# Hybrid block with adaptive norm, S5 scan, GLU and second recurrent layer

A Trainium2 kernel in Tile, and a series of changes to it. Each change is traced through the code, then its result is given.

The kernel normalizes and modulates the input, then streams forty weight units through the tensor engine, most of them while a seventeen-pass loop runs the sixteen steps of an S5 scan. Each fp32 operand of those units is split into a high and a low `F32R` tile, and three matmuls form the product. The generator `units()` yields between groups of matmuls, and `fill(n)` places those groups between the stages of the S5 steps; PE and DVE keep the written order inside the loop. Weights pass through the two-slot tags `wraw`, `whi` and `wlo`, and S5 tiles rotate through the tags of `s5`. Dependencies recorded on each tile, DRAM tiles such as `wd` and `yd` included, become the semaphore waits that order the engines and DMAs.

## The inputs

The reference program's inputs, by name, type and shape:

~~~text
x: float32 [1, 512, 1024]
c: float32 [1, 1024]
ada_w: float32 [2, 1024, 3072]
ada_b: float32 [2, 3072]
norm_w: float32 [2, 1024]
s5_w_in: float32 [1, 1024, 4096]
s5_lambda_re: float32 [1, 128, 64]
s5_lambda_im: float32 [1, 128, 64]
s5_log_dt: float32 [1, 128]
s5_b_re: float32 [1, 128, 64, 16]
s5_b_im: float32 [1, 128, 64, 16]
s5_c_re: float32 [1, 128, 16, 64]
s5_c_im: float32 [1, 128, 16, 64]
s5_d: float32 [1, 2048]
s5_w_glu: float32 [1, 2048, 2048]
s5_w_out: float32 [1, 2048, 1024]
gdn_w_in: float32 [1, 1024, 6160]
gdn_conv_w: float32 [1, 4, 4096]
gdn_a_log: float32 [1, 8]
gdn_dt_bias: float32 [1, 8]
gdn_norm_w: float32 [1, 256]
gdn_w_out: float32 [1, 2048, 1024]
final_norm_w: float32 [1024]
~~~

## The kernel

This version passes the check below. Parts that the changes do not touch are left out, as marked.

~~~python
from contextlib import ExitStack
import math
import numpy as np
import concourse.bass as bass
import concourse.tile as tile
from concourse import mybir
from concourse._compat import with_exitstack
F32 = mybir.dt.float32
F32R = mybir.dt.float32r
U32 = mybir.dt.uint32
AF = mybir.ActivationFunctionType
ALU = mybir.AluOpType
ET = mybir.EngineType
PSUM = bass.MemoryType.PSUM
DRAM = bass.MemoryType.DRAM
P = 128
T = 512
D = 1024
DI = 2048
KT = D // P
EPS = 1e-6
RND = 12582912.0
NF = 3
RPAD = 56
TWO_PI_LO = 6.283185
# ... lines 26 to 34 left out
def hybrid_kernel(ctx: ExitStack, tc: tile.TileContext, a, out, dbg=None):
    nc = tc.nc
    V, S, G, TE, SY = nc.vector, nc.scalar, nc.gpsimd, nc.tensor, nc.sync
    cpool = ctx.enter_context(tc.tile_pool(name="cpool", bufs=1))
    dpool = ctx.enter_context(tc.tile_pool(name="dpool", bufs=1, space=DRAM))
    wst = ctx.enter_context(tc.tile_pool(name="wst", bufs=2))
    rpad = ctx.enter_context(tc.tile_pool(name="rpad", bufs=1, side="right"))
    rpad.tile([P, RPAD], F32, name="rpad")
    cst = cpool.tile([P, 514], F32, name="cst")
# ... lines 44 to 48 left out
    mods = cpool.tile([P, 48], F32, name="mods")
    adab = cpool.tile([P, 48], F32, name="adab")
    nw = cpool.tile([P, 24], F32, name="nw")
    cact = cpool.tile([P, D], F32, name="cact")
    mhalf = cpool.tile([P, 4], F32, name="mhalf")
    V.memset(mhalf, -0.5)
    one1 = cpool.tile([P, P], F32, name="one1")
    V.memset(one1, 1.0)
    cols = cpool.tile([P, 4], F32, name="cols")
# ... lines 58 to 62 left out
    def load_raw(src, n=1024):
        raw = wst.tile([P, 1024], F32, tag="wraw", name="wraw", bufs=2)
        load_raw.last = SY.dma_start(raw[:, 0:n], src).ins
        return raw[:, 0:n]
    def split(src, hi, lo):
        i = S.copy(hi, src).ins
        V.tensor_tensor(out=lo, in0=src, in1=hi.bitcast(F32), op=ALU.subtract)
        return i
    def split_w(raw, n=1024):
        hi = wst.tile([P, 1024], F32R, tag="whi", name="whi")
        lo = wst.tile([P, 1024], F32R, tag="wlo", name="wlo")
        split(raw, hi[:, 0:n], lo[:, 0:n])
        return hi, lo
    def load_w(src, n=1024):
        return split_w(load_raw(src, n), n)
    def mm3(ps, whi, wlo, xhi, xlo, start, stop):
        TE.matmul(ps, whi, xhi, start=start, stop=False)
        TE.matmul(ps, whi, xlo, start=False, stop=False)
        TE.matmul(ps, wlo, xhi, start=False, stop=stop)
    def ada_load(n, pool, bufs):
        aw = pool.tile([P, D], F32, tag="adaw", name="adaw", bufs=bufs)
        SY.dma_start(aw, a["adaw"][n])
        return aw
    def ada_acc(n, aw):
        return V.scalar_tensor_tensor(out=aw, in0=aw, scalar=1.0, in1=cact, op0=ALU.mult, op1=ALU.mult,
                                      accum_out=mods[:, n:n + 1]).ins
    def ada_late(n, pool):
        with tc.issue_after(load_raw.last):
            ada_acc(n, ada_load(n, pool, 2))
    def ada_fix(lo, n):
        V.tensor_tensor(out=mods[:, lo:lo + n], in0=mods[:, lo:lo + n], in1=adab[:, lo:lo + n], op=ALU.add)
    def scale_cols(l, k, n=1):
        c = l * 24 + 8 + k
        V.scalar_tensor_tensor(out=acol[:, l * 8 + k:l * 8 + k + n], in0=mods[:, c:c + n], scalar=1.0,
                               in1=nw[:, l * 8 + k:l * 8 + k + n], op0=ALU.add, op1=ALU.mult)
    def col_sums(sq, n, pc, start, stop):
        for c in range(n):
            TE.matmul(pc[:, c:c + 1], sq[:, c * P:(c + 1) * P], one1[:, 0:1], start=start and c == 0,
                      stop=stop and c == n - 1)
    def rstd_col(parts, n, pool, pc, after=None):
        for i, sq in enumerate(parts):
            col_sums(sq, n, pc, i == 0, i == len(parts) - 1)
        rc = pool.tile([P, 4], F32, tag="rc", name="rc", bufs=2)
# ... lines 106 to 109 left out
    def rstd_row(rc, n, pb):
        for c in range(n):
            TE.matmul(pb[:, c * P:(c + 1) * P], rc[:, c:c + 1].to_broadcast([P, P]), ident, start=(c == 0), stop=(c == n - 1))
    def norm_tile(x_k, rstd, ac, bc, hi, lo, pool, n=T):
        t = pool.tile([P, n], F32, tag="nt", name="nt", bufs=2)
        V.tensor_tensor(out=t[:, 0:n], in0=x_k, in1=rstd, op=ALU.mult)
        h = pool.tile([P, n], F32, tag="nh", name="nh", bufs=2)
# ... lines 117 to 119 left out
    ud = dpool.tile([16, P, T], F32, name="ud")
    yd = [dpool.tile([P, T], F32, name=f"yd{i}") for i in range(16)]
    szd = dpool.tile([16, P, T], F32, name="szd")
    x1d = dpool.tile([KT, P, T], F32, name="x1d")
    wd = dpool.tile([3, 4, 2, 64, 64], F32, name="wd")
    acol = cpool.tile([P, 16], F32, name="acol")
    ptx = ExitStack()
    partp = ptx.enter_context(tc.tile_pool(name="partp", bufs=1, reuse_waits="tile"))
    part = {}
    def slot(m, dtype=F32):
        part[m] = partp.tile([P, T], dtype, tag=f"p{m}", name=f"p{m}")
        return part[m]
    sB = ExitStack()
    hB = ExitStack()
    hp = hB.enter_context(tc.tile_pool(name="hp", bufs=1, side="right"))
    hhi = [hp.tile([P, T], F32R, name=f"hhi{k}") for k in range(KT)]
    hlo = [hp.tile([P, T], F32R, name=f"hlo{k}") for k in range(KT)]
    sp = sB.enter_context(tc.tile_pool(name="sp", bufs=1))
    t4 = sp.tile([P, 64], F32, name="t4")
    r4 = sp.tile([P, 64], F32, name="r4")
    pw = sp.tile([P, 64, 3, 4], F32, name="pw")
    qT = sp.tile([P, 3, 64], F32, name="qT")
    up = sB.enter_context(tc.tile_pool(name="up", bufs=2))
    def put_u(i, ps):
        u = up.tile([P, T], F32, tag="u", name="u")
        S.copy(u, ps)
        SY.dma_start(ud[i], u)
    def s5_params():
        used = [T, -1]
        def tmp(w=P):
            if used[0] + w > T:
                used[:] = [0, used[1] + 1]
                slot(used[1])
            used[0] += w
            return part[used[1]][:, used[0] - w:used[0]]
        def tmp2(c=2):
            return tmp(c * P).rearrange("p (c n) -> p c n", c=c)
# ... lines 157 to 186 left out
        V.tensor_scalar(out=nr, in0=av[:, 0, :], scalar1=1.0, scalar2=None, op0=ALU.subtract)
        vq = tmp2()
        V.tensor_tensor(out=vq[:, 0, :], in0=nr, in1=lre, op=ALU.mult)
        V.tensor_tensor(out=t1, in0=av[:, 1, :], in1=lim, op=ALU.mult)
        V.tensor_tensor(out=vq[:, 0, :], in0=vq[:, 0, :], in1=t1, op=ALU.add)
        V.tensor_tensor(out=vq[:, 1, :], in0=av[:, 1, :], in1=lre, op=ALU.mult)
        V.tensor_tensor(out=t1, in0=nr, in1=lim, op=ALU.mult)
        V.tensor_tensor(out=vq[:, 1, :], in0=vq[:, 1, :], in1=t1, op=ALU.subtract)
        for c in range(2):
            V.tensor_tensor(out=vq[:, c, :], in0=vq[:, c, :], in1=den, op=ALU.mult)
        V.tensor_copy(qT[:, 0, :], vq[:, 0, 64:P])
        V.tensor_scalar(out=qT[:, 1, :], in0=vq[:, 0, 64:P], scalar1=-1.0, scalar2=None, op0=ALU.mult)
        V.tensor_copy(qT[:, 2, :], vq[:, 1, 64:P])
        V.memset(vq[:, 0, 64:P], 1.0)
        V.memset(vq[:, 1, 64:P], 0.0)
        V.tensor_copy(pw[:, :, 0:2, 0].rearrange("p q c -> p c q"), vq[:, :, 64:P])
        V.memset(pw[:, :, 2, 0], -1.0)
        ta = tmp2()
        tb = tmp2()
        for e in range(1, 5):
            v2 = tmp2(3)
            V.tensor_tensor(out=ta, in0=vq[:, 0:2], in1=av[:, 0:1, :].to_broadcast([P, 2, P]), op=ALU.mult)
            V.tensor_tensor(out=tb, in0=vq[:, 0:2], in1=av[:, 1:2, :].to_broadcast([P, 2, P]), op=ALU.mult)
            V.tensor_tensor(out=v2[:, 0, :], in0=ta[:, 0, :], in1=tb[:, 1, :], op=ALU.subtract)
            V.tensor_tensor(out=v2[:, 1, :], in0=ta[:, 1, :], in1=tb[:, 0, :], op=ALU.add)
            V.tensor_scalar(out=v2[:, 2, 0:64], in0=v2[:, 1, 0:64], scalar1=-1.0, scalar2=None, op0=ALU.mult)
            vq = v2
            G.dma_start(wd[:, 4 - e].rearrange("c g q n -> (g q) c n"), vq[:, :, 0:64])
            if e < 4:
                V.tensor_copy(pw[:, :, 0:2, e].rearrange("p q c -> p c q"), vq[:, 0:2, 64:P])
                V.tensor_scalar(out=pw[:, :, 2, e], in0=vq[:, 0, 64:P], scalar1=-1.0, scalar2=None, op0=ALU.mult)
    with tc.tile_pool(name="xa", bufs=1, side="right") as xa, tc.tile_pool(name="psA", bufs=1, space=PSUM) as psA:
        x_sb = xa.tile([P, KT, T], F32, name="x_sb")
        xv = a["xp"].rearrange("(k p) t -> p k t", p=P)
        crow = xa.tile([1, D], F32, name="crow")
        one_row = xa.tile([1, P], F32, name="one_row")
# ... lines 223 to 229 left out
        acc = [psA.tile([P, T], F32, tag=f"acc{m}", name=f"acc{m}") for m in range(6)]
        pc = psA.tile([P, T], F32, tag="acc6", name="pc")
        pb = psA.tile([P, T], F32, tag="acc7", name="pb")
        def warm(rhs, n=1):
            for _ in range(n):
                TE.matmul(acc[5][:, 0:rhs.shape[-1]], one1, rhs, start=True, stop=True)
        def loads(k):
            return ada_load(k, xa, 5), ada_load(8 + k, xa, 5), load_raw(a["wina"][k])
        def fix2(k):
            V.tensor_tensor(out=mods[:, k:k + 9:8], in0=mods[:, k:k + 9:8], in1=adab[:, k:k + 9:8], op=ALU.add)
        def mod_cols(k, aw0, aw1):
            ada_acc(k, aw0)
            ada_acc(8 + k, aw1)
            fix2(k)
            scale_cols(0, k)
        def norm_nt(k, rstd):
            t = xa.tile([P, T], F32, tag="nt", name="nt", bufs=2)
            V.tensor_tensor(out=t, in0=x_sb[:, k, :], in1=rstd, op=ALU.mult)
            return t, xa.tile([P, T], F32, tag="nh", name="nh", bufs=2)
        def norm_hi(k, th):
            for o in (hhi[k], th[1]):
                S.activation(out=o, in_=th[0], func=AF.Identity, scale=acol[:, k:k + 1], bias=mods[:, k:k + 1])
        def norm_lo(k, th):
            return V.tensor_tensor(out=hlo[k], in0=th[1], in1=hhi[k].bitcast(F32), op=ALU.subtract).ins
        def get_w(k):
            w = [wst.tile([P, 1024], F32R, tag=t, name=t) for t in ("whi", "wlo")]
            S.copy(w[0], ld[k][2])
            return w
        ld = {0: loads(0)}
        with tc.high_priority(), tc.manual_schedule(engines={ET.PE, ET.DVE, ET.Activation}):
            sqs = [xa.tile([P, T], F32, name=f"sq{k}") for k in range(KT)]
            def silu(q):
                S.activation(out=cact[:, q * T:(q + 1) * T], in_=acc[q], func=AF.Silu)
            def sq(k):
                S.activation(out=sqs[k], in_=x_sb[:, k, :], func=AF.Square)
            def add(i, j):
                V.tensor_tensor(out=sqs[i], in0=sqs[i], in1=sqs[j], op=ALU.add)
# ... lines 267 to 290 left out
            rc = xa.tile([P, 64], F32, name="rc0")[:, 0:4]
# ... lines 292 to 297 left out
            rs = xa.tile([P, T], F32, name="rs")
            acc += [psA.tile([P, T], F32, tag=f"acc{m}", name=f"acc{m}") for m in (6, 7)]
            for k in range(KT):
                t = norm_nt(k, rs if k else pb)
                norm_hi(k, t)
                if k == 0:
# ... lines 304 to 309 left out
                if k == KT - 1:
                    mod_cols.last = lo
                for i, (wp, x) in enumerate(((w[0], hhi), (w[1], hhi), (w[0], hlo))):
                    for m in range(8):
                        TE.matmul(acc[m], wp[:, m * P:(m + 1) * P], x[k], start=k == 0 and i == 0,
                                  stop=k == KT - 1 and i == 2)
                if k < KT - 1:
                    ada_acc(9 + k, ld[k + 1][1])
# ... lines 318 to 322 left out
        for m in range(8):
            if m % 2:
                V.tensor_copy(slot(8 + m), acc[m])
            else:
                S.copy(slot(8 + m), acc[m])
            SY.dma_start(ud[m], part[8 + m])
    s5 = sB.enter_context(tc.tile_pool(name="s5", bufs=2, reuse_waits="tile"))
    zz = sB.enter_context(tc.tile_pool(name="zz", bufs=1, reuse_waits="tile"))
    cl = [zz.tile([P, 4, 2, P], F32, name=f"cl{i}") for i in range(2)]
    tl = [zz.tile([P, 4, P], F32, name=f"tl{i}") for i in range(2)]
    st = [zz.tile([P, 2, 4, P + 16], F32, name=f"st{i}") for i in range(2)]
    r4t = [zz.tile([P, 4, P], F32, name=f"r4t{i}") for i in range(2)]
    for t in cl + tl + st + r4t:
        G.memset(t, 0.0)
    pS5 = ExitStack()
    psm = pS5.enter_context(tc.tile_pool(name="psm", bufs=2, space=PSUM, reuse_waits="tile"))
    ps5 = pS5.enter_context(tc.tile_pool(name="ps5", bufs=1, space=PSUM, reuse_waits="tile"))
    def unit_kind(n):
        return n if n < 6 else n + 2 if n < 22 else n - 16
    def unit_src(n):
        return a["winb"][unit_kind(n)] if n < 24 else a["wglu"][2 * (n - 24)]
    raws, pairs, lo_next = {}, {}, [0]
    def get_raw(n):
        if n < 40:
            raws[n] = load_raw(unit_src(n))
    def get_hi(n):
        if n < 40:
            pairs[n] = [wst.tile([P, 1024], F32R, tag=t, name=t) for t in ("whi", "wlo")]
            S.copy(pairs[n][0], raws[n])
    def next_lo():
        n = lo_next[0]
        if n in pairs:
            hi, lo = pairs[n]
            V.tensor_tensor(out=lo, in0=raws.pop(n), in1=hi.bitcast(F32), op=ALU.subtract)
            get_raw(n + 2)
            lo_next[0] += 1
    def gelu_a(ks):
        for k in ks:
            gelu_a.last = S.activation(out=part[8 + k], in_=part[8 + k], func=AF.Gelu_apprx_tanh).ins
    yAx = ExitStack()
    yA = []
    def split_hi(k):
        S.copy(yA[0][k], part[8 + k])
    def split_lo(k):
        V.tensor_tensor(out=yA[1][k], in0=part[8 + k], in1=yA[0][k].bitcast(F32), op=ALU.subtract)
    ends = []
    def unit_end():
        for n, ps in ends:
            get_hi(n + 2)
            if n < 24 and unit_kind(n) < 8:
                put_u(8 + unit_kind(n), ps)
            elif n < 24:
                z = up.tile([P, T], F32, tag="u", name="z")
                S.activation(out=z, in_=ps, func=AF.Silu)
                SY.dma_start(szd[unit_kind(n) - 8], z)
            else:
                S.copy(slot(n - 24), ps)
        ends.clear()
    def half_pool(x, nm):
        p = x.enter_context(tc.tile_pool(name=nm + "p", bufs=1, side="right", reuse_waits="tile"))
        return [[p.tile([P, T], F32R, name=f"{nm}{q}{k}") for k in range(8)] for q in ("hi", "lo")]
    def unit(n):
        ps = psm.tile([P, T], F32, tag="mm", name="ps_mm" if n < 24 else "ps_gh")
        whi, wlo = pairs.pop(n)
        xh, xl = (hhi, hlo) if n < 24 else yA
        for k in range(KT):
            mm3(ps, whi[:, k * P:(k + 1) * P], wlo[:, k * P:(k + 1) * P], xh[k], xl[k],
                k == 0, k == KT - 1)
            if k == 3:
                next_lo()
            if k < KT - 1:
                yield
        ends.append((n, ps))
        if n != 23:
            unit_end()
        yield
    def first_pair(n):
        hB.close()
        yA.extend(half_pool(yAx, "yA"))
        with tc.high_priority(300):
            for k in range(4):
                split_hi(k)
            unit_end()
            for k in range(4, 8):
                split_hi(k)
        ps = [psm.tile([P, T], F32, tag="mm", name="ps_gh") for _ in range(2)]
        seq = [(j, q, 0, k) for j in range(2) for k in range(KT) for q in range(2)]
        seq += [(j, 0, 1, k) for j in range(2) for k in range(KT)]
        for i, (j, q, x, k) in enumerate(seq):
            TE.matmul(ps[j], pairs[n + j][q][:, k * P:(k + 1) * P], yA[x][k], start=x + q + k == 0, stop=x == 1 and k == KT - 1)
            if x == 1 and k == KT - 1:
                ends.append((n + j, ps[j]))
                pairs.pop(n + j)
            if i == 3:
                next_lo()
            elif i % 3 == 2:
                if 5 < i < 30:
                    split_lo(i // 3 - 2)
                if i == 41:
                    unit_end()
                if i == 44:
                    next_lo()
                if i == 47:
                    unit_end()
                yield
    def units():
        for n in range(40):
            if n == 24:
                yield from first_pair(n)
            elif n != 25:
                yield from unit(n)
    us = units()
    def fill(n):
        for _ in range(n):
            next(us, None)
    def flat(x):
        return x.rearrange("p q b -> p (q b)")
    class Step:
        def __init__(self, i):
            self.i, self.par, self.q4 = i, i % 2, slice(4 * (i % 4), 4 * (i % 4) + 4)
    steps = [Step(i) for i in range(16)]
    quad = {}
    def s5_quad(n):
        cC = s5.tile([P, 2, 16, 16], F32, tag="cC", name="cC")
        bT = s5.tile([P, 3, 16, 16], F32, tag="bT", name="bT", bufs=1)
        dm = s5.tile([P, 16, 16], F32, tag="dm", name="dm")
        bb = s5.tile([P, 2, 16, 16], F32, tag="bb", name="bb")
        ns = slice(16 * n, 16 * n + 16)
        SY.dma_start(cC, a["cC"].rearrange("p (c g m) -> p c g m", c=2, m=16)[:, :, ns, :])
        SY.dma_start(bT, a["bT"].rearrange("p (c g m) -> p c g m", c=3, m=16)[:, :, ns, :])
        SY.dma_start(dm, a["dm"].rearrange("p (g m) -> p g m", m=16)[:, ns, :])
        quad[n] = cC, dm, bb, bT
    def s5_quad_b(n):
        cC, dm, bb, bT = quad[n]
        ns = slice(16 * n, 16 * n + 16)
        ys = [s5.tile([P, 2, 16, 16], F32, tag=f"y{i}", name=f"y{i}", bufs=1) for i in range(2)]
        V.tensor_tensor(out=ys[0], in0=bT[:, 0:2], in1=qT[:, 0:2, ns].unsqueeze(3).to_broadcast([P, 2, 16, 16]), op=ALU.mult)
        V.tensor_tensor(out=ys[1], in0=bT[:, 1:3],
                        in1=qT[:, 2:3, ns].unsqueeze(3).to_broadcast([P, 2, 16, 16]), op=ALU.mult)
        V.tensor_tensor(out=bb, in0=ys[0], in1=ys[1], op=ALU.subtract)
    def s5_wt(s, q):
        s.wt = s5.tile([P, 3, 256], F32, tag="wt", name="wt", bufs=1)
        for c, src in enumerate((0, 2, 1)):
            q.dma_start(s.wt[:, c, :], wd[src].rearrange("j g q n -> (j g) (q n)")[:, 256 * s.i:256 * s.i + 256]
                        .unsqueeze(1).to_broadcast([8, 16, 256]))
    def s5_load(i):
        s = steps[i]
        s.bB = s5.tile([P, 3, 256], F32, tag="bB", name="bB")
        SY.dma_start(s.bB, a["bB"].rearrange("p (c n) -> p c n", c=3)[:, :, 256 * i:256 * i + 256])
        s.U = s5.tile([P, 4, P], F32, tag="U", name="U", bufs=3)
        for j in range(4):
            SY.dma_start(s.U[32 * j:32 * j + 32], ud[i].rearrange("(q r) (j b) -> j r q b", r=32, j=4)[j])
        return s
    def s5_angle(s):
        s.tau = s5.tile([P, 4, P], F32, tag="tau", name="tau", bufs=1)
        s.kr = s5.tile([P, 4, P], F32, tag="kr", name="kr", bufs=1)
        for q in range(4):
            S.activation(out=s.tau[:, q, :], in_=iota, func=AF.Copy, scale=t4[:, 4 * s.i + q:4 * s.i + q + 1])
        S.activation(out=s.kr, in_=s.tau, func=AF.Identity, bias=rnd_c)
    def s5_frac(s):
        V.scalar_tensor_tensor(out=s.tau, in0=s.kr, scalar=RND, in1=s.tau, op0=ALU.subtract, op1=ALU.subtract)
    def s5_sincos(s):
        s.tc = s5.tile([P, 4, P], F32, tag="tcos", name="tcos")
        s.ts = s5.tile([P, 4, P], F32, tag="tsin", name="tsin")
        S.activation(out=s.ts, in_=s.tau, func=AF.Sin, scale=-TWO_PI_LO)
        S.activation(out=s.kr, in_=s.tau, func=AF.Abs)
        return S.activation(out=s.tc, in_=s.kr, func=AF.Sin, scale=-TWO_PI_LO, bias=hpi_c).ins
    def s5_side(s):
        qs = slice(4 * s.i, 4 * s.i + 4)
        S.copy(r4t[s.par][:, :, 1:P], r4[:, qs].unsqueeze(2).to_broadcast([P, 4, P - 1]))
        S.copy(st[s.par][:, :, :, P:], quad[s.i // 4][2][:, :, s.q4, :])
    def s5_bl(s):
        ta = s5.tile([P, 2, 256], F32, tag="ta", name="ta", bufs=1)
        tb = s5.tile([P, 2, 256], F32, tag="tb", name="tb", bufs=1)
        V.tensor_tensor(out=ta, in0=s.bB[:, 0:2, :], in1=s.wt[:, 0:1, :].to_broadcast([P, 2, 256]), op=ALU.mult)
        V.tensor_tensor(out=tb, in0=s.bB[:, 1:3, :], in1=s.wt[:, 1:3, :], op=ALU.mult)
        V.tensor_tensor(out=ta, in0=ta, in1=tb, op=ALU.add)
        s.bl = s5.tile([P, 2, 4, 2, 64], F32, tag="bl", name="bl")
        s.ta = ta
    def s5_mask(s):
        for g in range(2):
            S.activation(out=s.bl[:, :, :, g, :], in_=s.ta.rearrange("p c (q n) -> p c q n", n=64), func=AF.Copy,
                         scale=gmask[g])
    def s5_ca(s):
        cC = quad[s.i // 4][0]
        qs = slice(4 * s.i, 4 * s.i + 4)
        pwv = pw[:, qs].rearrange("p q c e -> p q (c e)")
        sh = [P, 4, 8, 16]
        xs = s5.tile(sh, F32, tag="xs", name="xs", bufs=1)
        xt = s5.tile(sh, F32, tag="xt", name="xt", bufs=1)
        for x, c in ((xs, 0), (xt, 1)):
            V.tensor_tensor(out=x, in0=cC[:, c, s.q4, :].unsqueeze(2).to_broadcast(sh),
                            in1=pwv[:, :, 4 * c:4 * c + 8].unsqueeze(3).to_broadcast(sh), op=ALU.mult)
        V.tensor_tensor(out=xs, in0=xs, in1=xt, op=ALU.subtract)
        s.xs = xs
    def s5_cl(s):
        for g in range(2):
            r = slice(64 * g, 64 * g + 64)
            S.copy(cl[s.par].rearrange("p q c (e g m) -> p (q c e) g m", e=4, g=2)[r, :, g, :],
                   s.xs[r].rearrange("p q x m -> p (q x) m"))
    def s5_v(s):
        s.psv = ps5.tile([P, 2, 4, P], F32, tag="v", name="ps_v")
        for c in range(2):
            for q in range(4):
                TE.matmul(s.psv[:, c, q, :], s.bl[:, c, q].rearrange("p g n -> p (g n)"), s.U[:, q, :], start=(q == 0),
                          stop=(q == 3))
    def rot(t):
        return t.unsqueeze(1).to_broadcast([P, 2, 4, P])
    def s5_rot(s):
        s.za = s5.tile([P, 2, 4, P], F32, tag="za", name="za")
        s.zb = s5.tile([P, 2, 4, P], F32, tag="zb", name="zb", bufs=1)
        V.tensor_tensor(out=s.za, in0=s.psv, in1=rot(s.tc), op=ALU.mult)
        V.tensor_tensor(out=s.zb, in0=s.psv, in1=rot(s.ts), op=ALU.mult)
    def s5_add(s):
        V.tensor_tensor(out=s.za[:, 0], in0=s.za[:, 0], in1=s.zb[:, 1], op=ALU.add)
        V.tensor_tensor(out=s.za[:, 1], in0=s.za[:, 1], in1=s.zb[:, 0], op=ALU.subtract)
    def s5_scan(s):
        for c in range(2):
            V.tensor_tensor_scan(out=flat(s.zb[:, c]), data0=flat(r4t[s.par]), data1=flat(s.za[:, c]), initial=0.0,
                                 op0=ALU.mult, op1=ALU.add)
    def s5_unrot(s):
        s.zc = s5.tile([P, 2, 4, P], F32, tag="za", name="zc")
        V.tensor_tensor(out=s.zc, in0=s.zb, in1=rot(s.tc), op=ALU.mult)
        V.tensor_tensor(out=s.zb, in0=s.zb, in1=rot(s.ts), op=ALU.mult)
    def s5_state(s):
        o = st[s.par]
        V.tensor_tensor(out=o[:, 0, :, 1:P], in0=s.zc[:, 0, :, 0:P - 1], in1=s.zb[:, 1, :, 0:P - 1], op=ALU.subtract)
        V.scalar_tensor_tensor(out=o[:, 1, :, 1:P], in0=s.zb[:, 0, :, 0:P - 1], scalar=-1.0,
                               in1=s.zc[:, 1, :, 0:P - 1], op0=ALU.mult, op1=ALU.subtract)
    def s5_y(s):
        s.psy = [ps5.tile([P, 2, P + 16], F32, tag="y", name="ps_y", bufs=3) for _ in range(2)]
        for q in range(4):
            for c in range(2):
                TE.matmul(s.psy[q // 2][:, q % 2, :], cl[s.par][:, q, c, :], st[s.par][:, c, q, :],
                          start=(q % 2 == 0 and c == 0), stop=(q % 2 == 1 and c == 1))
    def s5_kin(s):
        dm = quad[s.i // 4][1][:, s.q4, :]
        kc = s5.tile([P, 4, 16], F32, tag="kc", name="kc")
        s.kin = s5.tile([P, 4, P], F32, tag="kin", name="kin", bufs=1)
        for h in range(2):
            V.tensor_tensor(out=kc[:, 2 * h:2 * h + 2, :], in0=s.psy[h][:, :, P:], in1=dm[:, 2 * h:2 * h + 2, :], op=ALU.add)
        for g in range(2):
            S.activation(out=s.kin.rearrange("p q (j g m) -> p q j g m", j=4, g=2)[:, :, :, g, :],
                         in_=kc.unsqueeze(2).to_broadcast([P, 4, 4, 16]), func=AF.Copy, scale=gmask[g])
    def s5_kt(s):
        pkt = ps5.tile([P, 4, P], F32, tag="kt", name="ps_kt")
        for q in range(4):
            TE.transpose(pkt[:, q, :], s.kin[:, q, :], ident)
        for j in range(4):
            r = slice(32 * j, 32 * j + 32)
            S.copy(tl[s.par][r, :, 32 * j:P], pkt[r, :, 0:P - 32 * j])
    def s5_out(s):
        yb = s5.tile([P, 4, P], F32, tag="yb", name="yb")
        for q in range(4):
            TE.matmul(s.psy[q // 2][:, q % 2, 0:P], tl[s.par][:, q, :], s.U[:, q, :], start=False, stop=True,
                      skip_group_check=True)
        for h in range(2):
            S.copy(yb[:, 2 * h:2 * h + 2, :], s.psy[h][:, :, 0:P])
        for j in range(4):
            SY.dma_start(yd[s.i].rearrange("(q r) (j b) -> j r q b", r=32, j=4)[j], yb[32 * j:32 * j + 32])
        if s.i < 8:
            G.dma_start(slot(8 + s.i), yd[s.i])
    get_raw(0)
    get_raw(1)
    get_hi(0)
    next_lo()
    get_hi(1)
    s5_quad(0)
    cur = s5_load(0)
    fill(40)
    with tc.issue_after(mod_cols.last):
        s5_params()
    s5_wt(cur, G)
    s5_quad_b(0)
    s5_bl(cur)
    s5_mask(cur)
    s5_v(cur)
    s5_angle(cur)
    s5_frac(cur)
    s5_sincos(cur)
    s5_side(cur)
    s5_ca(cur)
    s5_angle(steps[1])
    prev = None
    yBx = ExitStack()
    yG_tags = ("tau", "kr", "tcos", "tcos", "tsin", "tsin", "xs", "xt")
    def gelu(t):
        S.activation(out=t, in_=t, func=AF.Gelu_apprx_tanh)
    with tc.manual_schedule(engines={mybir.EngineType.PE, mybir.EngineType.DVE}):
        for i in range(17):
            nxt = steps[i + 1] if i < 15 else None
            if i == 16:
                yG = [s5.tile([P, T], F32, tag=t, name="yG", bufs=2 if t[0] == "t" and len(t) == 4 else 1) for t in yG_tags]
                for k in range(7):
                    SY.dma_start(yG[k], yd[8 + k])
            if nxt:
                s5_wt(nxt, SY)
                s5_load(i + 1)
            if i in (1, 5, 10):
                s5_quad((i + 3) // 4)
            if prev:
                s5_y(prev)
            if cur:
                s5_rot(cur)
            fill(3)
            if prev:
                with tc.high_priority(300) if i == 9 else ExitStack():
                    s5_kin(prev)
            if i == 9:
                s5_angle(steps[10])
            if cur:
                s5_add(cur)
                s5_cl(cur)
            fill(2 - i % 2)
            if prev:
                s5_kt(prev)
            if nxt:
                s5_frac(nxt)
                s5_bl(nxt)
            if i == 16:
                for k in range(7):
                    gelu(yG[k])
            fill(2)
            if nxt:
                s5_mask(nxt)
            if cur:
                s5_scan(cur)
            fill(2)
            if prev:
                s5_out(prev)
            if cur:
                s5_unrot(cur)
            fill(4)
            if nxt:
                last = s5_sincos(nxt)
                s5_side(nxt)
            if i == 8:
                with tc.issue_after(last):
                    gelu_a(range(8))
            if i < 14 and i != 8:
                s5_angle(steps[i + 2])
            if nxt:
                s5_v(nxt)
            if cur:
                s5_state(cur)
            if nxt:
                s5_ca(nxt)
            if i in (1, 5, 10):
                s5_quad_b((i + 3) // 4)
            fill(4)
            if i == 16:
                SY.dma_start(yG[7], yd[15])
                gelu(yG[7])
                yAx.close()
                yBhi, yBlo = half_pool(yBx, "yB")
                with tc.high_priority(300):
                    yb_last = [split(yG[k], yBhi[k], yBlo[k]) for k in range(8)][3]
            prev, cur = cur, nxt
    pS5.close()
    sB.close()
    def glu_half(m, hf, ps, yh, yl):
        with tc.issue_after(yb_last) if m else ExitStack():
            whi, wlo = load_w(a["wglu"][2 * m + hf])
        for k in range(8):
            mm3(ps, whi[:, k * P:(k + 1) * P], wlo[:, k * P:(k + 1) * P], yh[k], yl[k], k == 0, k == 7)
            if k < 7:
                yield
    gHx = ExitStack()
    gHp = gHx.enter_context(tc.tile_pool(name="gHp", bufs=1, reuse_waits="tile"))
    gH = [gHp.tile([P, T], F32R, name=f"gH{k}") for k in range(16)]
    xn = a["xn"].rearrange("(k p) t -> p k t", p=P)
    lx = ExitStack()
    x1p = lx.enter_context(tc.tile_pool(name="x1p", bufs=1, reuse_waits="tile"))
    x1_sb = x1p.tile([P, KT, T], F32, name="x1_sb")
    wbp = lx.enter_context(tc.tile_pool(name="wbp", bufs=1, reuse_waits="tile"))
    wbh = wbp.tile([P, 16, 256], F32R, name="wbh")
    wbl = wbp.tile([P, 16, 256], F32R, name="wbl")
    def load_wb(n):
        raw = load_raw(a["s5o_b"][n]).rearrange("p (k c) -> p k c", k=4)
        split(raw, wbh[:, 4 * n:4 * n + 4, :], wbl[:, 4 * n:4 * n + 4, :])
    pC = ExitStack()
    psg = pC.enter_context(tc.tile_pool(name="psg", bufs=2, space=PSUM, reuse_waits="tile"))
    pso = pC.enter_context(tc.tile_pool(name="pso", bufs=1, space=PSUM, reuse_waits="tile"))
    def bank(n, nm):
        return pso.tile([P, T], F32, tag=f"o{n}", name=nm)
    with tc.tile_pool(name="gp", bufs=2, reuse_waits="tile") as gp:
        acc = [bank(m, f"o{m}") for m in range(6)]
        gs = {}
        def out_a(k, w):
            split(gs.pop(k), gH[k], slot(k, F32R))
            for m in range(6):
                mm3(acc[m], w[0][:, m * P:(m + 1) * P], w[1][:, m * P:(m + 1) * P], gH[k], part[k], k == 0, k == 15)
        for m in range(16):
            ps = psg.tile([P, T], F32, tag="g", name="ps_g")
# ... lines 717 to 720 left out
            yr = gp.tile([P, T], F32, tag="yr", name="yr2", bufs=4)
            zr = gp.tile([P, T], F32, tag="zr", name="zr")
# ... lines 723 to 726 left out
            th = gp.tile([P, T], F32, tag="th", name="th")
# ... lines 728 to 738 left out
        acc2 = [psg.tile([P, T], F32, tag="g", name="ps_ob") for m in range(2)]
        def out_b(m, hf, ks):
            for k in ks:
                ghi, glo = [g[k].rearrange("p (j b) -> p j b", j=4)[:, :, 64 * hf:64 * hf + 64] for g in (gH, part)]
                mm3(acc2[m][:, 256 * hf:256 * hf + 256], wbh[:, k, m * P:(m + 1) * P], wbl[:, k, m * P:(m + 1) * P],
                    ghi, glo, k == 0, k == 15)
# ... lines 745 to 752 left out
    ob = wb_x.enter_context(tc.tile_pool(name="ob", bufs=1, reuse_waits="tile"))
    sacc = ob.tile([P, T], F32, name="sacc")
    def resid(m, ps, hf=None):
# ... lines 756 to 759 left out
        sq = sacc if m == 0 else ob.tile([P, T], F32, tag="sq", name="sq")
# ... lines 761 to 765 left out
    hp2 = hx.enter_context(tc.tile_pool(name="hp2", bufs=1, side="right", reuse_waits="tile"))
    ghi_ = hp2.tile([P, KT, T], F32R, name="g_hhi")
    glo_ = hp2.tile([P, KT, T], F32R, name="g_hlo")
    fwx = ExitStack()
    fw = fwx.enter_context(tc.tile_pool(name="fw", bufs=1, side="right", reuse_waits="tile"))
    fwh = fw.tile([P, 8, NF * P], F32R, name="fwh")
    fwl = fw.tile([P, 8, NF * P], F32R, name="fwl")
    def norm1_col(hf, sq):
        hs = slice(256 * hf, 256 * hf + 256)
        return rstd_col((sacc[:, hs], sq[:, hs]), 2, ob, bank(4, "pc1"))
# ... lines 776 to 820 left out
    NH = 32
    zt = ctx.enter_context(tc.tile_pool(name="ztp", bufs=1, reuse_waits="tile")).tile([P, 16, T], F32, name="zt")
    kx = ExitStack()
    keep = kx.enter_context(tc.tile_pool(name="keep", bufs=1, reuse_waits="tile"))
    kq = keep.tile([P, 8, 2, T], F32, name="kq")
    cw = keep.tile([P, 32, 4], F32, name="cw")
    gcol = keep.tile([P, 18], F32, name="gcol")
    sm = keep.tile([P, 21, NH], F32, name="sm")
    SY.dma_start(cw, a["cw"].rearrange("p (n k) -> p n k", k=4))
    SY.dma_start(gcol, a["gcol"])
    ad_d = dpool.tile([4, NH, 1024], F32, name="ad_d")
    td_d = dpool.tile([2, 4, NH, 1024], F32, name="td_d")
# ... lines 833 to 836 left out
    aq = keep.tile([P, 2, NH, P], F32, name="aq")
    cvx = ExitStack()
    cvp = cvx.enter_context(tc.tile_pool(name="cvp", bufs=2, side="right", reuse_waits="tile"))
    def conv(ps, n, dst):
        ac = cvp.tile([P, T], F32, tag="ac", name="ac")
# ... lines 842 to 847 left out
    def conv_qk(m, ps):
        conv(ps, (m // 2) + 8 * (1 - m % 2), kq[:, m // 2, m % 2, :])
# ... lines 850 to 853 left out
    psm = pj.enter_context(tc.tile_pool(name="psm2", bufs=3, space=PSUM, reuse_waits="tile"))
    ps2 = pj.enter_context(tc.tile_pool(name="ps2", bufs=1, space=PSUM, reuse_waits="tile"))
    gtx = ExitStack()
    gt = gtx.enter_context(tc.tile_pool(name="gt", bufs=2, side="right", reuse_waits="tile"))
    gsp = gt.tile([P, 2, NH], F32, name="gsp", bufs=1)
    c_gtr = gt.tile([P, P], F32R, name="c_gtr", bufs=1)
    V.tensor_copy(c_gtr, c_gt)
    def proj(m, pool=None):
        ps = (pool or psm).tile([P, T], F32, tag="mm", name="ps_mm2")
# ... lines 863 to 867 left out
    def stats(h):
        for w in range(2):
            pt = ps2.tile([P, 4, P], F32, tag="tr", name="ps_tr", bufs=2)
# ... lines 871 to 873 left out
            for n in range(4):
                j = gt.tile([P, P], F32, tag="junk", name="junk")
                S.activation(out=j, in_=pt[:, n, :], func=AF.Square, accum_out=dst[:, n * 8 + h:n * 8 + h + 1])
    def gates():
        raw = gt.tile([P, P], F32, name="lraw", bufs=1)
        SY.dma_start(raw, a["wgl"])
        wl = gt.tile([P, KT, 2, 16], F32R, name="wl", bufs=1)
        split(raw.rearrange("p (k c) -> p k c", c=16), wl[:, :, 0, :], wl[:, :, 1, :])
        ps = psm.tile([P, T], F32, tag="mm", name="ps_lg")
# ... lines 883 to 885 left out
        lgr = gt.tile([32, T], F32, name="lgr", bufs=1)
        V.tensor_copy(lgr, ps[0:32])
        return lgr
    def gates_b(lgr):
        pt = ps2.tile([P, 4, 32], F32, tag="tr", name="ps_lt", bufs=2)
        for n in range(4):
            TE.transpose(pt[:, n, :], lgr[:, n * P:(n + 1) * P], ident[0:32, 0:32])
        lg = gt.tile([P, 4, 16], F32, name="lg", bufs=1)
# ... lines 894 to 902 left out
        ea = gt.tile([P, 8], F32, name="ea", bufs=1)
# ... lines 904 to 914 left out
        grnd = gt.tile([P, NH], F32R, name="grnd", bufs=1)
# ... lines 916 to 918 left out
        pg = ps2.tile([P, 2, NH], F32, tag="tr", name="ps_g2", bufs=2)
# ... lines 920 to 938 left out
    def decay(hh):
        for n in range(4):
            g4 = slice(n * 8 + hh * 4, n * 8 + hh * 4 + 4)
            pd = ps2.tile([P, 4, P], F32, tag=("tr", "kk")[n % 2], name="ps_d", bufs=2)
            for w, e in enumerate((V, G)):
                gu = gt.tile([P, 4, P], F32R, tag=f"gu{w}", name="gu", bufs=1)
# ... lines 945 to 947 left out
            dt = dts[n, hh] = gt.tile([P, 4, P], F32, tag="dt", name="dt", bufs=4)
# ... lines 949 to 951 left out
    def decay_kk(n, hh):
        dt = dts[n, hh]
        for h4 in range(4):
            h = hh * 4 + h4
            nh = n * 8 + h
            pk = ps2.tile([P, 2, P], F32, tag="kk", name="ps_kk", bufs=2)
# ... lines 958 to 966 left out
    DQ = G
# ... lines 968 to 988 left out
    def merge32(st_):
        for g in range(2):
            q0 = 16 * g
            x1 = mx[g].rearrange("p (a b) -> p a b", b=32)
            pm = ps2.tile([P, 16, 32], F32, tag="kk", name="ps_m1", bufs=2)
# ... lines 994 to 1009 left out
    def merge64(st_):
        A, B = slice(0, 64), slice(64, P)
        for g in range(4):
            q0 = 8 * g
            x2 = mx[g].rearrange("p (a b) -> p a b", b=64)
            pm = ps2.tile([P, 8, 64], F32, tag="kk", name="ps_m2", bufs=2)
# ... lines 1016 to 1051 left out
    vt = vx.enter_context(tc.tile_pool(name="vtp", bufs=1, reuse_waits="tile")).tile([P, 4, 8, 2, P], F32, name="vt")
    for m in range(16):
        vs = cvp.tile([P, T], F32, tag="vs", name="vs")
        conv(proj(16 + m), 16 + m, vs)
        pt = ps2.tile([P, 4, P], F32, tag="tr", name="ps_tr", bufs=2)
# ... lines 1057 to 1062 left out
    def z_tile(m, pool=None):
        S.activation(out=zt[:, m, :], in_=proj(32 + m, pool), func=AF.Silu)
# ... lines 1065 to 1074 left out
    rp = rx.enter_context(tc.tile_pool(name="rp", bufs=2, reuse_waits="tile"))
    psm = rx.enter_context(tc.tile_pool(name="psz", bufs=2, space=PSUM, reuse_waits="tile"))
    ps3 = rx.enter_context(tc.tile_pool(name="ps3", bufs=1, space=PSUM, reuse_waits="tile"))
    o_sb = vt
    junk = cact[:, 0:256]
    stt = [rp.tile([P, 256], F32, name=f"st{h}", bufs=1) for h in range(8)]
    live = {}
    def step_a(n, h):
# ... lines 1083 to 1085 left out
        if n > 0:
            pq = live["pq", nh] = ps3.tile([P, 2, 256], F32, tag="pq", name="ps_pq", bufs=2)
# ... lines 1088 to 1090 left out
    def step_b(n, h):
# ... lines 1092 to 1094 left out
        py = ps3.tile([P, 256], F32, tag="py", name="ps_y3")
        TE.matmul(py, aq[:, 0, nh, :], v, start=True, stop=True)
        y = live["y", nh] = rp.tile([P, 256], F32, tag="y", name="y")
        S.copy(y, py)
        if n > 0:
            qs = live["qs", nh] = rp.tile([P, 256], F32, tag="qs", name="qs")
            S.activation(out=qs, in_=live.pop(("pq", nh))[:, 1, :], func=AF.Copy, scale=c_egc[:, nh:nh + 1])
        if n < 3:
            pkd = ps3.tile([P, P], F32, tag="ot", name="ps_kd")
            TE.transpose(pkd, kq[:, h, 0, cs], ident)
            kd = live["kd", nh] = rp.tile([P, P], F32, tag="kd", name="kd")
            S.activation(out=kd, in_=pkd, func=AF.Copy, scale=c_c2[:, nh:nh + 1])
    def step_c(n, h):
# ... lines 1108 to 1110 left out
        if n < 3:
            pS = ps3.tile([P, 256], F32, tag="ps", name="ps_S")
# ... lines 1113 to 1118 left out
        po = ps3.tile([P, 256], F32, tag="po", name="ps_o")
# ... lines 1120 to 1125 left out
    def finish(h):
# ... lines 1127 to 1132 left out
        for w in range(2):
            pot = ps3.tile([P, T], F32, tag=("ps", "ot")[w], name="ps_ot")
# ... lines 1135 to 1138 left out
    def z_parts(ms):
        for m in ms:
            ps = psm.tile([P, T], F32, tag="mm", name="ps_mm2")
# ... lines 1142 to 1150 left out
    zdone = 0
    def fill(n):
        nonlocal zdone
        while zdone < n and next(zs, 0) is None:
            zdone += 1
# ... lines 1156 to 1178 left out
    with tc.tile_pool(name="fg", bufs=1, reuse_waits="tile") as fg, \
            tc.tile_pool(name="fp", bufs=2, reuse_waits="tile") as fp, \
            tc.tile_pool(name="fwp", bufs=1, side="right", reuse_waits="tile") as fwp, \
            tc.tile_pool(name="psf", bufs=1, space=PSUM, reuse_waits="tile") as psf:
        acc2 = [psf.tile([P, T], F32, tag=f"f{m}", name=f"f{m}") for m in (6, 7)]
        acc = [psf.tile([P, T], F32, tag=f"f{m}", name=f"f{m}") for m in range(6)]
        x2 = fp.tile([P, KT, T], F32, name="x2", bufs=1)
        sacc = fp.tile([P, T], F32, name="sacc2", bufs=1)
        def resid2(m, ps, hf=None):
            c = slice(0, T) if hf is None else slice(256 * hf, 256 * hf + 256)
            if hf in (None, 0):
                xr = fp.tile([P, T], F32, tag=f"xs{m % 2}", name="xr2")
# ... lines 1191 to 1194 left out
            sq = sacc if m == 0 else fp.tile([P, T], F32, tag="sq", name="sq")
# ... lines 1196 to 1201 left out
        wbh = fwp.tile([P, 16, 256], F32R, name="vbh")
        wbl = fwp.tile([P, 16, 256], F32R, name="vbl")
        gh = fg.tile([P, 16, T], F32R, name="vgh")
        gl = fg.tile([P, 16, T], F32R, name="vgl")
# ... lines 1206 to 1215 left out
        def out2_b(m, hf, ks):
            hs = slice(256 * hf, 256 * hf + 256)
            for k in ks:
                mm3(acc2[m][:, hs], wbh[:, k, m * P:(m + 1) * P], wbl[:, k, m * P:(m + 1) * P], gh[:, k, hs],
                    gl[:, k, hs], k == 0, k == 15)
        def norm2_col(hf, sq):
            hs = slice(256 * hf, 256 * hf + 256)
            return rstd_col((sacc[:, hs], sq[:, hs]), 2, fp, psf.tile([P, T], F32, tag="f4", name="pc2"))
        def norm2(hf, rc):
            hs = slice(256 * hf, 256 * hf + 256)
            pb = psf.tile([P, T], F32, tag="f5", name="pb2")
# ... lines 1227 to 1291 left out
_OUTS = [((8, 128, 512), "float32")]
def kernel(**inputs):
# ... lines 1294 to 1298 left out
    for name, v in lay.items():
        arrays[f"in_{name}_dram"] = v
        args[name] = nc.dram_tensor(f"in_{name}_dram", v.shape, mybir.dt.from_np(v.dtype), kind="ExternalInput").ap()
    shape, dtype = _OUTS[0]
    out = nc.dram_tensor("out_0_dram", shape, mybir.dt.from_np(np.dtype(dtype)), kind="ExternalOutput").ap()
# ... lines 1304 to 1309 left out
~~~

## The check

Each version is built for the chip and then run in the instruction-level simulator with its race detector on. The run must end, and the outputs must be finite and agree with the reference within bounds. A version can fail by a data race (a PSUM bank conflict among them), a semaphore race, a deadlock, NaN or inf, wrong values, a read of memory that it has not written, or a refusal by the build. The simulator fills memory that was never written with NaN and refuses most reads of bytes that still belong to an earlier tile. Tile gives a tile its slot at its first write; tiles of one tag take their slots in the order in which the code first writes them, while other ready work may be reordered; a deadlock over slots is found when the kernel is built.

## Change 1, to the kernel above

~~~diff
--- before.py
+++ after.py
@@ -211,7 +211,8 @@
             V.tensor_tensor(out=v2[:, 1, :], in0=ta[:, 1, :], in1=tb[:, 0, :], op=ALU.add)
             V.tensor_scalar(out=v2[:, 2, 0:64], in0=v2[:, 1, 0:64], scalar1=-1.0, scalar2=None, op0=ALU.mult)
             vq = v2
-            G.dma_start(wd[:, 4 - e].rearrange("c g q n -> (g q) c n"), vq[:, :, 0:64])
+            for c, src in enumerate((0, 2, 1)):
+                SY.dma_start(wd[c, 4 - e].rearrange("g q n -> (g q) n"), vq[:, src, 0:64])
             if e < 4:
                 V.tensor_copy(pw[:, :, 0:2, e].rearrange("p q c -> p c q"), vq[:, 0:2, 64:P])
                 V.tensor_scalar(out=pw[:, :, 2, e], in0=vq[:, 0, 64:P], scalar1=-1.0, scalar2=None, op0=ALU.mult)
@@ -341,7 +342,7 @@
         return n if n < 6 else n + 2 if n < 22 else n - 16
     def unit_src(n):
         return a["winb"][unit_kind(n)] if n < 24 else a["wglu"][2 * (n - 24)]
-    raws, pairs, lo_next = {}, {}, [0]
+    raws, pairs, lo_within, lo_next = {}, {}, [True], [0]
     def get_raw(n):
         if n < 40:
             raws[n] = load_raw(unit_src(n))
@@ -388,49 +389,17 @@
         for k in range(KT):
             mm3(ps, whi[:, k * P:(k + 1) * P], wlo[:, k * P:(k + 1) * P], xh[k], xl[k],
                 k == 0, k == KT - 1)
-            if k == 3:
+            if k == 3 and lo_within[0]:
                 next_lo()
             if k < KT - 1:
                 yield
         ends.append((n, ps))
-        if n != 23:
+        if lo_within[0]:
             unit_end()
         yield
-    def first_pair(n):
-        hB.close()
-        yA.extend(half_pool(yAx, "yA"))
-        with tc.high_priority(300):
-            for k in range(4):
-                split_hi(k)
-            unit_end()
-            for k in range(4, 8):
-                split_hi(k)
-        ps = [psm.tile([P, T], F32, tag="mm", name="ps_gh") for _ in range(2)]
-        seq = [(j, q, 0, k) for j in range(2) for k in range(KT) for q in range(2)]
-        seq += [(j, 0, 1, k) for j in range(2) for k in range(KT)]
-        for i, (j, q, x, k) in enumerate(seq):
-            TE.matmul(ps[j], pairs[n + j][q][:, k * P:(k + 1) * P], yA[x][k], start=x + q + k == 0, stop=x == 1 and k == KT - 1)
-            if x == 1 and k == KT - 1:
-                ends.append((n + j, ps[j]))
-                pairs.pop(n + j)
-            if i == 3:
-                next_lo()
-            elif i % 3 == 2:
-                if 5 < i < 30:
-                    split_lo(i // 3 - 2)
-                if i == 41:
-                    unit_end()
-                if i == 44:
-                    next_lo()
-                if i == 47:
-                    unit_end()
-                yield
     def units():
         for n in range(40):
-            if n == 24:
-                yield from first_pair(n)
-            elif n != 25:
-                yield from unit(n)
+            yield from unit(n)
     us = units()
     def fill(n):
         for _ in range(n):
@@ -462,8 +431,8 @@
         V.tensor_tensor(out=bb, in0=ys[0], in1=ys[1], op=ALU.subtract)
     def s5_wt(s, q):
         s.wt = s5.tile([P, 3, 256], F32, tag="wt", name="wt", bufs=1)
-        for c, src in enumerate((0, 2, 1)):
-            q.dma_start(s.wt[:, c, :], wd[src].rearrange("j g q n -> (j g) (q n)")[:, 256 * s.i:256 * s.i + 256]
+        for c in range(3):
+            q.dma_start(s.wt[:, c, :], wd[c].rearrange("j g q n -> (j g) (q n)")[:, 256 * s.i:256 * s.i + 256]
                         .unsqueeze(1).to_broadcast([8, 16, 256]))
     def s5_load(i):
         s = steps[i]
@@ -581,7 +550,7 @@
         for j in range(4):
             SY.dma_start(yd[s.i].rearrange("(q r) (j b) -> j r q b", r=32, j=4)[j], yb[32 * j:32 * j + 32])
         if s.i < 8:
-            G.dma_start(slot(8 + s.i), yd[s.i])
+            SY.dma_start(slot(8 + s.i), yd[s.i])
     get_raw(0)
     get_raw(1)
     get_hi(0)
@@ -589,10 +558,10 @@
     get_hi(1)
     s5_quad(0)
     cur = s5_load(0)
-    fill(40)
+    fill(48)
     with tc.issue_after(mod_cols.last):
         s5_params()
-    s5_wt(cur, G)
+    s5_wt(cur, S)
     s5_quad_b(0)
     s5_bl(cur)
     s5_mask(cur)
@@ -608,6 +577,7 @@
     yG_tags = ("tau", "kr", "tcos", "tcos", "tsin", "tsin", "xs", "xt")
     def gelu(t):
         S.activation(out=t, in_=t, func=AF.Gelu_apprx_tanh)
+    lo_within[0] = False
     with tc.manual_schedule(engines={mybir.EngineType.PE, mybir.EngineType.DVE}):
         for i in range(17):
             nxt = steps[i + 1] if i < 15 else None
@@ -624,16 +594,21 @@
                 s5_y(prev)
             if cur:
                 s5_rot(cur)
+            if i == 9:
+                for k in (3, 4, 5):
+                    split_lo(k)
             fill(3)
             if prev:
-                with tc.high_priority(300) if i == 9 else ExitStack():
-                    s5_kin(prev)
-            if i == 9:
-                s5_angle(steps[10])
+                s5_kin(prev)
             if cur:
                 s5_add(cur)
+            if i == 9:
+                for k in (6, 7):
+                    split_lo(k)
+            if cur:
                 s5_cl(cur)
-            fill(2 - i % 2)
+            fill(1)
+            next_lo()
             if prev:
                 s5_kt(prev)
             if nxt:
@@ -648,6 +623,7 @@
             if cur:
                 s5_scan(cur)
             fill(2)
+            unit_end()
             if prev:
                 s5_out(prev)
             if cur:
@@ -659,12 +635,13 @@
             if i == 8:
                 with tc.issue_after(last):
                     gelu_a(range(8))
-            if i < 14 and i != 8:
+            if i < 14:
                 s5_angle(steps[i + 2])
             if nxt:
                 s5_v(nxt)
             if cur:
                 s5_state(cur)
+            next_lo()
             if nxt:
                 s5_ca(nxt)
             if i in (1, 5, 10):
@@ -677,6 +654,18 @@
                 yBhi, yBlo = half_pool(yBx, "yB")
                 with tc.high_priority(300):
                     yb_last = [split(yG[k], yBhi[k], yBlo[k]) for k in range(8)][3]
+            if i == 8:
+                hB.close()
+                yA.extend(half_pool(yAx, "yA"))
+                with tc.high_priority(300):
+                    for k in range(3):
+                        split_hi(k)
+                    unit_end()
+                    for k in range(3, 8):
+                        split_hi(k)
+                for k in range(3):
+                    split_lo(k)
+            unit_end()
             prev, cur = cur, nxt
     pS5.close()
     sB.close()
~~~

The change drops `first_pair`, issues `next_lo`, `unit_end` and the `yA` splits from fixed points of the step loop, and moves several DMAs to other queues, writing `wd` already permuted. Two things are to be checked: whether `pairs[n]` and `yA` are filled before the matmuls of `unit(n)` that read them, and whether the planes of `wd` reach `s.wt` in the order `s5_bl` expects.

`unit(n)` yields eight times, so `fill(48)` runs units 0 to 5, and the fills of 3, 1, 2, 2, 4 and 4 in iteration i run units 6+2i and 7+2i. In the loop a `next_lo()` follows step four of each unit and a `unit_end()` step eight, the places where `unit` itself calls them during `fill(48)`. During unit n, `next_lo()` writes the low half of pair n+1 and `unit_end()` the high half of pair n+2, so `pairs[n]` is complete when unit n pops it.

Unit 24 opens iteration 9. The end of iteration 8 writes all eight high tiles of `yA` and low tiles 0 to 2. Low tiles 3 to 5 precede `fill(3)`, which reads k = 0 to 2; tiles 6 and 7 precede `fill(1)`, which reads k = 3. Each read follows its write, and `gelu_a(range(8))`, which writes `part[8 + k]`, stands earlier in iteration 8 than every split.

`s5_params` stores `vq` planes 0, 2, 1 as `wd` planes 0, 1, 2, and `s5_wt` copies plane c to plane c. `s.wt` therefore holds real, negated imaginary and imaginary parts, the same order as the kernel above gives `s5_bl`. `wd` and `yd` are tracked DRAM tiles, so the moved DMAs that read them still wait for the writes that fill them.

Verdict: it passes the check.

Result: the version passed the check.

## Change 2, to the kernel above

~~~diff
--- before.py
+++ after.py
@@ -581,7 +581,7 @@
         for j in range(4):
             SY.dma_start(yd[s.i].rearrange("(q r) (j b) -> j r q b", r=32, j=4)[j], yb[32 * j:32 * j + 32])
         if s.i < 8:
-            G.dma_start(slot(8 + s.i), yd[s.i])
+            SY.dma_start(slot(8 + s.i), yd[s.i])
     get_raw(0)
     get_raw(1)
     get_hi(0)
@@ -589,10 +589,10 @@
     get_hi(1)
     s5_quad(0)
     cur = s5_load(0)
-    fill(40)
+    fill(48)
     with tc.issue_after(mod_cols.last):
         s5_params()
-    s5_wt(cur, G)
+    s5_wt(cur, S)
     s5_quad_b(0)
     s5_bl(cur)
     s5_mask(cur)
~~~

The change raises `fill(40)` to `fill(48)` ahead of `s5_params` and moves the `slot(8 + s.i)` loads and the first `s5_wt` off the G queue. Two things are to be checked: whether the first `s5_wt` reads `wd` only after the G-queue writes have landed, and whether `gelu_a(range(8))` precedes the `split_hi` calls of `first_pair` that read `part[8 + k]`.

`G.dma_start(wd[:, 4 - e]` fills `wd` in four DMAs, and `s5_wt(cur, S)` reads it. `wd` is a tile of `dpool`, so the dependency is recorded and the ACT queue waits for their completion semaphores. The Trainium skill's page "DMA: Bandwidth & Descriptors" makes that wait, not the queue, what orders dependent DMAs.

Even iterations take 17 steps and odd ones 16, so 48 + 132 = 180 steps precede iteration 8. Its fills reach 183, 185, 187, 189 and then 193 in the first `fill(4)`. Units 0 to 23 use 192, so step 193 enters `first_pair` and issues every `split_hi` ahead of `gelu_a(range(8))`. `part[15]` was already loaded by `s5_out(prev)`.

The eight `split_lo` calls sit at i = 8 to 29 of `seq`, in later steps, after `gelu_a`. Each subtracts the stored high tile from the activated `part[8 + k]`, so `yA[0][k]` plus `yA[1][k]` is the activated value up to the rounding of the low tile to `F32R`. The matmuls omit only `wlo` times the low tile, a term scaled by the weights' rounding remainder.

Verdict: it passes the check.

Result: the version passed the check.

## Change 3, on top of change 1

~~~diff
--- before.py
+++ after.py
@@ -577,7 +577,6 @@
     yG_tags = ("tau", "kr", "tcos", "tcos", "tsin", "tsin", "xs", "xt")
     def gelu(t):
         S.activation(out=t, in_=t, func=AF.Gelu_apprx_tanh)
-    lo_within[0] = False
     with tc.manual_schedule(engines={mybir.EngineType.PE, mybir.EngineType.DVE}):
         for i in range(17):
             nxt = steps[i + 1] if i < 15 else None
~~~

The change removes `lo_within[0] = False`, so `unit` keeps calling `next_lo` and `unit_end` itself while the step loop also calls them. Two things are to be checked: whether the paired calls keep `lo_next`, `raws` and `pairs` in step with the units, and whether the `unit_end` of unit 23, now ahead of `hB.close()` and the `split_hi` calls, leaves a schedule without a slot deadlock.

Inside unit n, step k = 3 calls `next_lo()`, which subtracts for pair n+1, loads raw n+3 and sets `lo_next` to n+2. Pair n+2 enters `pairs` only when `unit_end()` of unit n calls `get_hi(n + 2)`. The loop's own `next_lo()` runs between those points, finds `n in pairs` false and issues nothing. The unit's `unit_end()` clears `ends`, so the loop's `unit_end()` iterates over an empty list. Each counter therefore advances once per unit.

For the second unit of an iteration, the subtraction now sits inside the first `fill(4)`. Its `wlo` slot was freed by the matmuls of unit n-1, earlier on PE, and its raw and high tiles already exist.

Unit 23's `unit_end()` issues `get_hi(25)` and `put_u(15, ps)`. Raw 25 was requested during unit 22, and of the two `whi` slots the one of pair 23 is freed by unit 23's own matmuls. The `u` slots are freed by earlier stores to `szd` and `ud`. None of this needs `yA` or the space that `hB.close()` releases, so no circle of slots forms.

Verdict: it passes the check.

Result: the version passed the check.

## Change 4, on top of change 1

~~~diff
--- before.py
+++ after.py
@@ -431,8 +431,8 @@
         V.tensor_tensor(out=bb, in0=ys[0], in1=ys[1], op=ALU.subtract)
     def s5_wt(s, q):
         s.wt = s5.tile([P, 3, 256], F32, tag="wt", name="wt", bufs=1)
-        for c in range(3):
-            q.dma_start(s.wt[:, c, :], wd[c].rearrange("j g q n -> (j g) (q n)")[:, 256 * s.i:256 * s.i + 256]
+        for c, src in enumerate((0, 2, 1)):
+            q.dma_start(s.wt[:, c, :], wd[src].rearrange("j g q n -> (j g) (q n)")[:, 256 * s.i:256 * s.i + 256]
                         .unsqueeze(1).to_broadcast([8, 16, 256]))
     def s5_load(i):
         s = steps[i]
~~~

The change makes `s5_wt` read the planes of `wd` in the order 0, 2, 1 instead of 0, 1, 2. Two things are to be checked: whether the planes of `s.wt` hold the components that `s5_bl` multiplies with `s.bB`, given how `s5_params` writes `wd`, and whether each read of `wd` is ordered after the SY-queue writes that fill it.

In the version it starts from, `for c, src in enumerate((0, 2, 1)):` in `s5_params` writes `vq[:, src, 0:64]` to `wd[c, 4 - e]`. Plane 0 of `wd` is the real part, plane 1 is `vq` plane 2, and plane 2 is `vq` plane 1. `v2[:, 2, 0:64]` is `v2[:, 1, 0:64]` times -1.0, so `wd` holds real, negated imaginary, imaginary.

`s5_wt` now applies (0, 2, 1) a second time. `s.wt` plane 1 takes `wd[2]`, the imaginary part, and plane 2 takes `wd[1]`, its negative. `s5_bl` multiplies `s.bB[:, 1:3, :]` by `s.wt[:, 1:3, :]` and adds the product to `ta`, so both cross terms change sign and the input weights are multiplied by the conjugate of the factor in `wd`. This holds for all four powers e = 1 to 4 and all sixteen steps.

The reads of `wd` remain ordered: it is a tracked DRAM tile, and each read waits for the SY writes to complete. Well-ordered but sign-flipped planes pass through `s.bl` into the matmuls of `s5_v`, and the scan accumulates wrong inputs.

Verdict: it gives wrong values.

Result: the version gave wrong values.

~~~text
output 0 (1, 512, 1024): relative error 4.920e-02 (under 2e-2 is asked for); farthest at (0, 231, 80): 12.84035873413086 for 10.714484214782715
~~~
